# A change to a kernel

A Trainium2 kernel in Tile. Each change is traced through the code before it is run; then its result is given, and at the end why.

## The inputs

From the reference program:

~~~python
D_MODEL = 1024
BATCH = 1
SEQ = 1024
DEPTH = 2
GRID_W = 64
CTX_LEN = 256
N_MOD = 6
EPS = 1e-6
ROPE_THETA = 10000.0
BLOCK = 128
CONV_DIM = 512
MLA_HEADS = 8
MLA_Q_LORA = 256
MLA_KV_LORA = 128
MLA_NOPE = 64
MLA_ROPE = 32
MLA_V = 64
SWA_HEADS = 16
SWA_KV_HEADS = 4
SWA_HEAD_DIM = 64
WINDOW = 128
N_EXPERTS = 16
EC_CAPACITY = 2
D_FF_EXPERT = 1024
AB_SPLITS = [CONV_DIM, 2 * CONV_DIM, 3 * CONV_DIM, 3 * CONV_DIM + MLA_Q_LORA, 3 * CONV_DIM + MLA_Q_LORA + MLA_KV_LORA]
AB_IN = 3 * CONV_DIM + MLA_Q_LORA + MLA_KV_LORA + MLA_ROPE
AB_OUT = CONV_DIM + MLA_HEADS * MLA_V
SWA_QKV = (SWA_HEADS + 2 * SWA_KV_HEADS) * SWA_HEAD_DIM
N_EVEN = (DEPTH + 1) // 2
N_ODD = DEPTH // 2
kernel_name = "hybrid_dit_conv_mla_swa_ecmoe"
_drawn_inputs = setup_inputs
def setup_inputs(seed: int = 0) -> dict:
    key = jax.random.key(seed)
    ks = jax.random.split(key, 32)
    nrm = jax.random.normal
    D, F, E = D_MODEL, D_FF_EXPERT, N_EXPERTS
    f32 = jnp.float32
    return {
        "x": nrm(ks[0], (BATCH, SEQ, D), f32),
        "c": nrm(ks[1], (BATCH, D), f32),
        "ctx": nrm(ks[2], (BATCH, CTX_LEN, D), f32),
        "c_ctx": nrm(ks[3], (D,), f32),
        "mod_w": nrm(ks[4], (DEPTH, D, N_MOD * D), f32) * (0.5 * D ** -0.5),
        "mod_b": nrm(ks[5], (DEPTH, N_MOD * D), f32) * 0.01,
        "norm1_g": 1.0 + 0.01 * nrm(ks[6], (DEPTH, D), f32),
        "norm2_g": 1.0 + 0.01 * nrm(ks[7], (DEPTH, D), f32),
        "ab_w_in": nrm(ks[8], (N_EVEN, D, AB_IN), f32) * D ** -0.5,
        "conv_w": nrm(ks[9], (N_EVEN, 3, CONV_DIM), f32) * 3 ** -0.5,
        "conv_b": nrm(ks[10], (N_EVEN, CONV_DIM), f32) * 0.01,
        "mla_q_norm_g": 1.0 + 0.01 * nrm(ks[11], (N_EVEN, MLA_Q_LORA), f32),
        "mla_w_uq": nrm(ks[12], (N_EVEN, MLA_Q_LORA, MLA_HEADS * (MLA_NOPE + MLA_ROPE)), f32) * MLA_Q_LORA ** -0.5,
        "mla_kv_norm_g": 1.0 + 0.01 * nrm(ks[13], (N_EVEN, MLA_KV_LORA), f32),
        "mla_w_ukv": nrm(ks[14], (N_EVEN, MLA_KV_LORA, MLA_HEADS * (MLA_NOPE + MLA_V)), f32) * MLA_KV_LORA ** -0.5,
        "ab_w_out": nrm(ks[15], (N_EVEN, AB_OUT, D), f32) * AB_OUT ** -0.5,
        "swa_w_qkv": nrm(ks[16], (N_ODD, D, SWA_QKV), f32) * D ** -0.5,
        "swa_sink": nrm(ks[17], (N_ODD, SWA_HEADS), f32) * 0.5,
        "swa_w_out": nrm(ks[18], (N_ODD, SWA_HEADS * SWA_HEAD_DIM, D), f32) * (SWA_HEADS * SWA_HEAD_DIM) ** -0.5,
        "router_w": nrm(ks[19], (DEPTH, D, E), f32) * D ** -0.5,
        "exp_w_gate": nrm(ks[20], (DEPTH, E, D, F), f32) * D ** -0.5,
        "exp_w_up": nrm(ks[21], (DEPTH, E, D, F), f32) * D ** -0.5,
        "exp_w_down": nrm(ks[22], (DEPTH, E, F, D), f32) * F ** -0.5,
        "final_g": 1.0 + 0.01 * nrm(ks[23], (D,), f32),
    }
def setup_inputs(seed=0):
    import zlib
    import numpy as np
    out = dict(_drawn_inputs(seed))
    spreads = {}
    factors = {'ctx': 8.452,
     'mod_b': 4.027,
     'norm1_g': 22.716,
     'norm2_g': 64.0,
     'conv_b': 200.0,
     'mla_q_norm_g': 200.0,
     'mla_w_uq': 10.469,
     'mla_kv_norm_g': 200.0,
     'swa_sink': 8.0,
     'final_g': 200.0,
     'c_ctx': 3.152,
     'mla_w_ukv': 3.641,
     'swa_w_qkv': 2.741,
     'swa_w_out': 2.749}
    for name, (base, spread) in spreads.items():
        noise = np.random.default_rng([zlib.crc32(name.encode()), seed]).standard_normal(out[name].shape)
        drawn = base * np.exp(spread * noise) if base else spread * noise
        out[name] = __import__('jax').numpy.asarray(drawn.astype(out[name].dtype))
    for name, factor in factors.items():
        out[name] = (out[name] * factor).astype(out[name].dtype)
    return out
~~~

## The kernel

This version passes the check below. Parts that the changes do not touch are left out, as marked.

~~~python
import numpy as np
from contextlib import ExitStack, contextmanager
import concourse.bass as bass
from concourse import mybir
from concourse._compat import with_exitstack
from concourse.masks import make_identity
F32 = mybir.dt.float32
QUEUES = {mybir.EngineType.PE, mybir.EngineType.Activation, mybir.EngineType.DVE, mybir.EngineType.Pool, mybir.EngineType.SP}
F32R = mybir.dt.float32r
BF16 = mybir.dt.bfloat16
I32 = mybir.dt.int32
U32 = mybir.dt.uint32
# ... lines 13 to 17 left out
D = 1024
NX = 1024
NC = 256
NT = NX + NC
TC = NC // 128
TX = NX // 128
TT = NT // 128
E = 16
# ... lines 26 to 56 left out
def hybrid_block_kernel(ctx, tc, A, out, dbg=None, upto=99):
# ... lines 58 to 75 left out
        bufs, banks = cur["tags"][tag]
# ... lines 77 to 104 left out
    def rstd(pool_, ss, n, dim, tag):
# ... lines 106 to 108 left out
        dve.tensor_scalar(v, ss, 1.0 / dim, EPS, op0=ALU.mult, op1=ALU.add)
        dve.tensor_scalar(y.bitcast(I32), v.bitcast(I32), -0.5, 1597463007.0, op0=ALU.mult, op1=ALU.add)
        for _ in range(3):
            dve.tensor_tensor(t, y, y, op=ALU.mult)
            dve.tensor_tensor(t, t, v, op=ALU.mult)
            dve.tensor_scalar(t, t, -0.5, 1.5, op0=ALU.mult, op1=ALU.add)
            dve.tensor_tensor(y, y, t, op=ALU.mult)
        return y
    def load_bcast(dst, src, offset, n):
        sp.dma_start(dst, _ap(src, offset, [[0, 128], [1, n]]))
# ... lines 119 to 124 left out
    def scale_rows(pool_, l, s, i, g):
        t = mod_bcast(pool_, l, s, i, f"A{i}_{s}")
        dve.scalar_tensor_tensor(t, t, 1.0, g, op0=ALU.add, op1=ALU.mult)
# ... lines 128 to 169 left out
    def layer0_mixer():
        rs = ExitStack()
        with sbuf("l0h") as hp, psum("l0p", A=(4, 1), B=(2, 1), C=(2, 1)):
            hT = [[hp.tile([128, 8, 256], F32R, name=f"hT{g}_{i}") for i in range(2)] for g in range(5)]
            with sbuf("l0x") as xp:
                ssx = xp.tile([128, TT], F32, name="ssx")
# ... lines 176 to 178 left out
                for t in range(TT):
                    xt = xp.tile([128, D], F32, tag="xt", bufs=TT, name="xt")
                    sp.dma_start(xt, A["xin"][t * 128:(t + 1) * 128, :])
                    xts.append(xt)
                ng = xp.tile([128, D], F32, name="ng")
                load_bcast(ng, A["norm1_g"], 0, D)
                A1, B1 = {}, {}
                for s in (1, 0):
                    A1[s] = scale_rows(xp, 0, s, 1, ng)
                    B1[s] = mod_bcast(xp, 0, s, 0, f"B1_{s}")
                rx = {}
                for t in range(TT):
                    s = 1 if t < TC else 0
                    h = xp.tile([128, D], F32, tag="h", bufs=2, name="h")
                    act.activation(h, xts[t], AF.Square, accum_out=ssx[:, t:t + 1])
                    if t % 2:
                        rx[t - 1] = rstd(xp, ssx[:, t - 1:t + 1], 2, D, "rx")
                for t in range(TT):
# ... lines 197 to 209 left out
            with sbuf("l0w") as wp:
# ... lines 211 to 218 left out
                        raw = wp.tile([128, 4, n], F32, tag="raw", bufs=2, name="raw")
                        sp.dma_start(raw, A["w_in"][kk * 512:(kk + 1) * 512, c0:c0 + n].rearrange("(k p) c -> p k c", p=128))
                        h_ = wp.tile([128, 4, n], F32R, tag="wh", bufs=3, name="wh")
# ... lines 222 to 226 left out
                for j in range(4):
# ... lines 228 to 240 left out
                    for g in range(5):
                        sl = slice(g * 256, (g + 1) * 256)
# ... lines 243 to 245 left out
                    for zo, yo, n in zc:
                        yy = y[:, yo:yo + n]
                        dve.tensor_scalar(yy, z[:, zo - 1:zo - 1 + n], cw[:, j, 0:1], None, op0=ALU.mult)
                        dve.scalar_tensor_tensor(yy, z[:, zo:zo + n], cw[:, j, 1:2], yy, op0=ALU.mult, op1=ALU.add)
                        dve.scalar_tensor_tensor(yy, z[:, zo + 1:zo + 1 + n], cw[:, j, 2:3], yy, op0=ALU.mult, op1=ALU.add)
                    for g in range(5):
                        sl = slice(g * 256, (g + 1) * 256)
                        dve.scalar_tensor_tensor(y[:, sl], y[:, sl], cw[:, j, 3:4], proj(0, g), op0=ALU.add, op1=ALU.mult)
# ... lines 254 to 271 left out
                load_bcast(glat[:, :256], A["mla_q_norm_g"], 0, 256)
                load_bcast(glat[:, 256:], A["mla_kv_norm_g"], 0, 128)
# ... lines 274 to 277 left out
                for t in range(TT):
# ... lines 279 to 286 left out
                    ss = wp.tile([128, 2], F32, tag="ssl", bufs=2, name="ssl")
                    act.activation(junk, p[:, :256], AF.Square, accum_out=ss[:, 0:1])
                    act.activation(junk[:, :128], p[:, 256:384], AF.Square, accum_out=ss[:, 1:2],
                                   scale=float(np.sqrt(2.0)))
                    r = rstd(wp, ss, 2, 256, "rl")
# ... lines 292 to 310 left out
                    ts = slice(t * 128, (t + 1) * 128)
# ... lines 312 to 317 left out
        with sbuf("l0a") as ap_:
            qtok = [ap_.tile([128, 8, 96], F32, name=f"qtok{t}") for t in range(TT)]
            V = [ap_.tile([128, 8, 2, 64], F32R, name=f"V{t}") for t in range(TT)]
            wk = [ap_.tile([128, 512], F32R, name=f"wk{i}") for i in range(2)]
            with sbuf("l0q") as qp, psum("l0v", A=(4, 1)):
# ... lines 323 to 336 left out
                for t in range(TT):
                    ts = slice(t * 128, (t + 1) * 128)
# ... lines 339 to 344 left out
                    for c in range(2):
# ... lines 346 to 349 left out
                        act.activation(qt[:, c * 4:(c + 1) * 4, :], p.rearrange("p (h d) -> p h d", d=96), AF.Copy, scale=sc)
# ... lines 351 to 362 left out
                if "q0" in dbg:
                    for t in range(TT):
# ... lines 365 to 369 left out
            with sbuf("l0b") as bp, psum("l0s", S=(2, 2), M=(1, 1), T=(2, 1), O=(1, 1)):
                qT = {}
                class Pair:
# ... lines 373 to 406 left out
                    def eM(self, u):
                        nm = self.bias(u)
                        act.activation(self.P[u][:, self.nk - 256:self.nk], self.Mb[:, u * 256:u * 256 + 256], AF.Exp,
                                       bias=nm, accum_out=self.sm[u][:, 0:1])
                    def e(self, u):
                        if self.g:
                            nm = self.bias(u)
                            act.activation(self.P[u][:, :1024], self.Sb[u], AF.Exp, bias=nm, accum_out=self.sm[u][:, 1:2])
# ... lines 415 to 419 left out
                    def T(self, u, c):
# ... lines 421 to 429 left out
                        us = slice(u * 128, (u + 1) * 128)
# ... lines 431 to 460 left out
                class Head:
                    def K(self, h, j):
# ... lines 463 to 474 left out
                        if j in (1, 3, 4):
                            t0 = {1: 0, 3: 4, 4: 8}[j]
                            n = min(4, TT - t0)
# ... lines 478 to 480 left out
                            ts = slice(t0 * 128, (t0 + n) * 128)
# ... lines 482 to 493 left out
                with tc.manual_schedule():
# ... lines 495 to 515 left out
    class Weights:
# ... lines 517 to 530 left out
            self.raws = [r for r in self.raws[self.turn:] + self.raws[:self.turn] if r[0] is not pool_]
            self.turn = 0
        def tile(self, shape):
            p, bufs = self.raws[self.turn]
            self.turn = (self.turn + 1) % len(self.raws)
            return p.tile(shape, F32, tag="raw", bufs=bufs, name="raw")
        def load(self, n=1):
            for src in self.todo[:n]:
                raw = self.tile([128, src.shape[0] // 128, src.shape[1]])
                sp.dma_start(raw, src.rearrange("(k p) f -> p k f", p=128))
                self.raw.append(raw)
            del self.todo[:n]
        def parts(self, raw, eng=None):
            wh, wl = [self.split.tile(list(raw.shape), F32R, tag=t, bufs=4, name=t) for t in ("wh", "wl")]
            act.copy(wh, raw)
            (eng or dve).tensor_sub(wl, raw, wh.bitcast(F32))
            return raw, wh, wl
        def convert(self, n, eng=None):
            for _ in range(n):
                self.ready.append(self.parts(self.raw.pop(0), eng))
        def get(self):
            if not self.ready:
                if not self.raw:
                    self.load()
                self.convert(1)
            return self.ready.pop(0)
    class OutWeights:
        def __init__(self, name, w_dram, bufs):
            self.st = ExitStack()
            self.pool = self.st.enter_context(sbuf(name))
            self.w_dram, self.bufs, self.raw = w_dram, bufs, []
            self.close = self.st.close
        def load(self, n):
            for c in range(len(self.raw), n):
                raw = self.pool.tile([128, 2, D], F32, tag="raw", bufs=self.bufs, name="raw")
                sp.dma_start(raw, self.w_dram[c * 256:(c + 1) * 256, :].rearrange("(k p) f -> p k f", p=128))
                self.raw.append(raw)
        def get(self, c):
            self.load(c + 1)
            return self.raw[c]
    class Out:
        def __init__(self, l, w_out, res_x, res_c, h2x_, acc_x_, W, wp):
            self.l, self.w_out, self.W, self.wp = l, w_out, W, wp
            self.src = lambda t: res_c(t) if t < TC else res_x(t - TC)
            self.acc = lambda t: (acc_c.rearrange("(t j) n -> t (j n)", j=4)[t * 128:(t + 1) * 128, :] if t < TC
                                  else acc_x_[(t - TC) * 128:(t - TC + 1) * 128, :])
            self.h2 = lambda t: (h2c[t * 128:(t + 1) * 128, :] if t < TC else h2x_[(t - TC) * 128:(t - TC + 1) * 128, :])
            self.wh, self.wl, self.mods, self.lg = [], [], {}, {}
            self.rr = {s: wp.tile([128, TX], F32, name=f"rr{s}") for s in range(2)}
        def weights(self, c):
            _, h_, l_ = self.W.parts(self.w_out.get(c))
            self.wh.append(h_)
            self.wl.append(l_)
        def gate(self, s):
# ... lines 585 to 599 stand in the diff
            self.i = t if t < TC else t - TC
        def load_y(self):
            self.yT = self.wp.tile([128, 8, 128], F32, tag="yT", bufs=2, name="yT")
            sp.dma_start(self.yT, yTd[:, :, self.t * 128:self.t * 128 + 128].rearrange("k p t -> p k t"))
        def load_x(self):
            self.xt = self.wp.tile([128, D], F32, tag="xt", bufs=2, name="xt")
            sp.dma_start(self.xt, self.o.src(self.t))
        def hi(self):
            self.yh, self.yl = [self.wp.tile([128, 8, 128], F32R, tag=n, bufs=2, name=n) for n in ("yh", "yl")]
            act.copy(self.yh, self.yT)
        def lo(self):
            dve.tensor_sub(self.yl, self.yT, self.yh.bitcast(F32))
        def M(self, n, ks):
            o, ns = self.o, slice(n * 512, (n + 1) * 512)
            if 0 in ks:
                self.pp[n] = bank("A", "pw")
            for k in ks:
                for a, b in ((self.yh, o.wl), (self.yh, o.wh), (self.yl, o.wh)):
                    pe.matmul(self.pp[n], a[:, k], b[k // 2][:, k % 2, ns], start=(k == 0 and b is o.wl),
                              stop=(k == 7 and a is self.yl))
                    yield
        def xn(self, n):
            if n == 0:
                self.x = self.wp.tile([128, D], F32, tag="xn", bufs=2, name="xn")
                self.ss = self.wp.tile([128, 2], F32, tag="ss", bufs=2, name="ss")
            ns = slice(n * 512, (n + 1) * 512)
            dve.tensor_tensor(self.x[:, ns], self.pp[n], self.o.mods[self.s][0][:, ns], op=ALU.mult)
            dve.tensor_add(self.x[:, ns], self.x[:, ns], self.xt[:, ns])
# ... lines 628 to 637 stand in the diff
            dve.tensor_scalar(v, self.ss[:, 0:1], self.ss[:, 1:2], D * EPS, op0=ALU.add, op1=ALU.add)
            dve.tensor_scalar(y.bitcast(I32), v.bitcast(I32), -0.5, 1597463007.0, op0=ALU.mult, op1=ALU.add)
            c = 1.0
            for _ in range(3):
                dve.scalar_tensor_tensor(t, y, v, y, op0=ALU.mult, op1=ALU.mult)
                dve.scalar_tensor_tensor(y, t, -3.0 / (c * c), y, op0=ALU.add, op1=ALU.mult)
# ... lines 644 to 649 stand in the diff
            dve.tensor_add(self.h, self.h, self.o.mods[self.s][2])
        def store(self):
            sp.dma_start(self.o.h2(self.t), self.h)
        def T(self, b):
            self.pt[b] = bank("B", "pxT")
            for j in range(4):
                pe.transpose(self.pt[b][:, j * 128:(j + 1) * 128], self.x[:, (b * 4 + j) * 128:(b * 4 + j + 1) * 128], ident)
        def copy(self, b):
            if b == 0:
                self.xT = self.wp.tile([128, 8, 128], F32, tag="xT", bufs=1, name="xT")
            act.copy(self.xT[:, b * 4:b * 4 + 4, :], self.pt[b].rearrange("p (k t) -> p k t", t=128))
        def R(self):
            lg = self.o.lg
            if self.s not in lg:
                lg[self.s] = bank("C", "lg")
            c0 = self.i * E
            for k in range(8):
                pe.matmul(lg[self.s][:, c0:c0 + E], self.xT[:, k], router[self.o.l, self.s][0][:, k], start=k == 0, stop=k == 7)
    def mixer_out(l, w_out, res_x, res_c, h2x_, acc_x_, routed, W):
        with sbuf("ow") as wp, psum("owp", A=(4, 1), B=(2, 1), C=(2, 1)), tc.manual_schedule(engines=QUEUES):
            o = Out(l, w_out, res_x, res_c, h2x_, acc_x_, W, wp)
            tiles = [OutTile(o, t) for t in list(range(TC, TT)) + ([0, 1] if l == 0 else [])]
            def run(g):
                for _ in g:
                    pass
            def take(g, n):
                for _ in range(n):
                    next(g, None)
            tiles[0].load_y()
# ... lines 679 to 685 stand in the diff
            tiles[0].hi()
            tiles[0].lo()
            for c in range(1, 4):
                o.weights(c)
            def steps(j):
                x, y, z = tiles[j], tiles[j - 1] if j else None, tiles[j + 1] if j + 1 < len(tiles) else None
                if j + 2 < len(tiles):
                    tiles[j + 2].load_y()
                if y:
                    y.xn(1)
                    y.keep()
                    y.sq(1)
                if z:
                    z.load_x()
                    if z.s not in o.mods:
                        o.gate(z.s)
                m0, m1 = x.M(0, range(8)), x.M(1, range(8))
                if j == 0:
                    for k in range(0, 8, 2):
                        yield from x.M(0, range(k, k + 2))
                        yield from x.M(1, range(k, k + 2))
                    x.xn(0)
                    x.sq(0)
                    z.hi()
                    z.lo()
                    x.T(0)
                    x.copy(0)
                    return
                for _ in range(9):
# ... lines 715 to 721 stand in the diff
                    yield
                y.R()
# ... lines 724 to 730 stand in the diff
                for _ in range(9):
                    next(m1)
# ... lines 733 to 758 stand in the diff
                    W.load(W.first)
            if l == 0:
                rest = steps(8)
                take(rest, 15)
                def more():
                    yield from rest
                    yield from steps(9)
                    yield from last(tiles[9])
            else:
                rest = last(tiles[7])
                next(rest)
                def more():
                    yield from rest
            fill = more()
            for _ in route_x(wp, o.lg[0], o.rr[0], l, tk, routed):
# ... lines 774 to 782 stand in the diff
            pool.dma_start(dbg[f"xm{l}"][NC:], acc_x_)
    def load_routers(tag, l, ss):
        with sbuf("rtr") as p:
            rw = p.tile([128, 8, E], F32, name="rw")
            sp.dma_start(rw, A["router_w"][l].rearrange("(k p) e -> p k e", p=128))
            for s in ss:
                rows = p.tile([24, 128], F32, tag="rrow", bufs=2, name="rrow")
                for i, r in enumerate((mod_row(l, s, 4), A["norm2_g"][l], mod_row(l, s, 3))):
                    sp.dma_start(rows[i * 8:i * 8 + 8, :], r.rearrange("(k p) -> k p", p=128))
                pc = bank(tag, "prc")
                pe.transpose(pc[:, :24], rows, ident[:24, :24])
                c = p.tile([128, 3, 8], F32, tag="rcol", bufs=2, name="rcol")
                act.copy(c, pc[:, :24].rearrange("p (r k) -> p r k", k=8))
                dve.scalar_tensor_tensor(c[:, 0], c[:, 0], 1.0, c[:, 1], op0=ALU.add, op1=ALU.mult)
                ra = rp.tile([128, 8, E], F32, tag="rA", bufs=2, name="rA")
                dve.tensor_tensor(ra, rw, c[:, 0].unsqueeze(2).to_broadcast([128, 8, E]), op=ALU.mult)
                pb = bank(tag, "prb")
                for k in range(8):
                    pe.matmul(pb[:, :E], c[:, 2, k:k + 1].to_broadcast([128, 128]), rw[:, k], start=k == 0, stop=k == 7)
                rb = rp.tile([128, E], F32, tag="rB", bufs=2, name="rB")
                act.copy(rb, pb[:, :E])
                router[l, s] = ra, rb
    def softmax_experts(wp, lg, rr, nt, l, s):
        W = [128, nt, E]
        lv = lg[:, :nt * E].rearrange("p (t e) -> p t e", e=E)
        m = wp.tile([128, nt], F32, tag=f"rm{s}", name="rm")
        aff = wp.tile(W, F32, tag=f"raff{s}", name="raff")
        dve.tensor_tensor(aff, lv, rr[:, :nt].unsqueeze(2).to_broadcast(W), op=ALU.mult)
        yield
        dve.tensor_tensor(aff, aff, router[l, s][1].unsqueeze(1).to_broadcast(W), op=ALU.add)
        yield
        dve.reduce_max(m, aff, axis=AX.X)
        yield
        dve.tensor_tensor(aff, aff, m.unsqueeze(2).to_broadcast(W), op=ALU.subtract)
        act.activation(aff, aff, AF.Exp)
        yield
        dve.reduce_sum(m, aff, axis=AX.X)
        yield
        dve.reciprocal(m, m)
        yield
        dve.tensor_tensor(aff, aff, m.unsqueeze(2).to_broadcast(W), op=ALU.mult)
        yield
        return aff
    def route_ctx(wp, lg, rr):
        cap = 2 * NC // E
        g = softmax_experts(wp, lg, rr, TC, 0, 1)
        while True:
            try:
                next(g)
            except StopIteration as done:
                aff = done.value
                break
        work = [wp.tile([E, NC], F32, tag="cwork", bufs=2, name="work") for i in range(2)]
        p = bank("B", "paf")
        for j in range(TC):
            pe.transpose(p[:E, j * 128:(j + 1) * 128], aff[:, j, :], ident)
        act.copy(work[0], p[:E, :NC])
        val = wp.tile([E, cap], F32, name="cval")
        ids = wp.tile([E, cap], U32, name="cids")
        for r in range(cap // 8):
            rs8 = slice(r * 8, r * 8 + 8)
            w, w2 = work[r % 2], work[(r + 1) % 2]
            dve.max(val[:, rs8], w)
            if r < cap // 8 - 1:
                dve.match_replace(w2, val[:, rs8], w, -1.0)
            dve.max_index(ids[:, rs8], val[:, rs8], w)
        idf = wp.tile([E, cap], F32, name="cidf")
        dve.tensor_copy(idf, ids)
        p = bank("B", "pidx")
        gi = rp.tile([128, E], I32, tag="cgi", name="cgi")
        gv = rp.tile([128, E], F32, tag="cgv", name="cgv")
        gg = rp.tile([128, 4], I32, tag="cgg", name="cgg")
        for j in range(4):
            js = slice(32 * j, 32 * j + 32)
            pe.matmul(p[js, :E], idf, ident[:E, :E], start=True, stop=True)
            pe.matmul(p[js, E:2 * E], val, ident[:E, :E], start=True, stop=True)
        for j in range(4):
            js = slice(32 * j, 32 * j + 32)
            dve.tensor_scalar(gi[js, :], p[js, :E], 4.0, float(j), op0=ALU.mult, op1=ALU.add)
            dve.tensor_copy(gg[js, :], p[js, j:E:4])
        dve.tensor_copy(gv, p[:, E:2 * E])
        return gi, gv, gg
    def route_x(wp, lg, rr, l, tk, routed):
        aff = yield from softmax_experts(wp, lg, rr, TX, l, 0)
# ... lines 867 to 872 left out
        for r in range(16):
            rs8 = slice(r * 8, r * 8 + 8)
# ... lines 875 to 884 left out
        dve.tensor_scalar(pair[:, :, 1].bitcast(I32), ids, tk[:, 417:418], None, op0=ALU.add)
# ... lines 886 to 927 left out
        dve.tensor_scalar(cm, val, tc_, None, op0=ALU.is_gt, op1=ALU.add, accum_out=g)
        yield
        dve.tensor_scalar(cm, val, tc_, None, op0=ALU.is_equal, op1=ALU.add, accum_out=q)
# ... lines 931 to 934 left out
        dve.tensor_scalar(x1, p[:, 0:1], -1.0, 128.0, op0=ALU.mult, op1=ALU.add)
# ... lines 936 to 945 left out
        dve.scalar_tensor_tensor(ind, p[:, 144:256], -2048.0, ind, op0=ALU.add, op1=ALU.mult)
# ... lines 947 to 953 left out
            gp = rp.tile([128, 2], F32, tag="gp", bufs=4, name="gp")
            pool.indirect_dma_start(out=gp, out_offset=None, in_=lists[l],
                                    in_offset=bass.IndirectOffsetOnAxis(ap=flat[:, e:e + 1], axis=0))
            return gp[:, 1:2].bitcast(I32), gp[:, 0:1]
        routed[0] = look_up
    def load_gates2(l, p):
        cg2 = None
        g2 = mod_bcast(p, l, 0, 5, "g2")
        if l == 0:
            cg2 = p.tile([128, 256], F32, name="cg2")
            for j in range(4):
                sp.dma_start(cg2[32 * j:32 * j + 32, :],
                             modr[0, 1, 5 * D + j * 256:5 * D + (j + 1) * 256].partition_broadcast(32))
        return g2, cg2
    class Last:
        def __init__(self, p):
            self.pool = p
            self.pick = p.tile([128, NX], F32R, name="pick")
            self.idf = p.tile([128, 1], F32, name="idf")
            self.yh, self.yl = [p.tile([128, D], F32R, name=n) for n in ("lyh", "lyl")]
        def choose(self, gi, tokens):
            load_bcast(tokens, A["tokens"], 0, NX)
            pool.tensor_copy(self.idf, gi)
            pool.tensor_scalar(self.pick, tokens, self.idf, None, op0=ALU.is_equal)
        def spread(self, t, tag):
            pp = []
            for n in range(2):
                ns = slice(n * 512, (n + 1) * 512)
                p = bank(tag, "plast")
                pe.matmul(p, self.pick[:, t * 128:(t + 1) * 128], self.yl[:, ns], start=True, stop=False)
                pe.matmul(p, self.pick[:, t * 128:(t + 1) * 128], self.yh[:, ns], start=False, stop=True)
                pp.append(p)
            return pp
    def moe(l, h2x_, acc_x_, routed, W, gates2, extra, last, then=None):
        gi, gv = {}, {}
        with sbuf("moe") as mp, psum("mop", A=(4, 1), B=(2, 1), C=(2, 1)):
            g2, cg2 = gates2
            if l == 0:
                cgi, cgv, cgg = routed[1]
            def prep(e):
                xg = mp.tile([128, D], F32, tag="xg", bufs=2, name="xg")
                gi[e], gv[e] = routed[0](e)
                pool.indirect_dma_start(out=xg, out_offset=None, in_=h2x_,
                                        in_offset=bass.IndirectOffsetOnAxis(ap=gi[e], axis=0))
                xh = mp.tile([128, 8, 128], F32R, tag="xh", bufs=2, name="xh")
                xl = mp.tile([128, 8, 128], F32R, tag="xl", bufs=2, name="xl")
                for b, p in enumerate(transposes8(xg)):
                    bs = slice(b * 4, b * 4 + 4)
                    hilo(xh[:, bs, :], xl[:, bs, :], p.rearrange("p (k t) -> p k t", t=128))
                return xh, xl
            def prep_ctx(e):
                cx = mp.tile([128, D], F32, tag="cx", name="cx")
                pool.indirect_dma_start(out=cx, out_offset=None, in_=h2c,
                                        in_offset=bass.IndirectOffsetOnAxis(ap=cgg[:, e // 4:e // 4 + 1], axis=0))
                cT = mp.tile([128, 8, 128], F32, tag="cT", bufs=1, name="cT")
                for b, p in enumerate(transposes8(cx)):
# ... lines 1010 to 1017 stand in the diff
                hh, hl = [], []
                if l == 0:
                    chT = mp.tile([128, 8, 32], F32, tag="chT", bufs=2, name="chT")
                for n in range(2):
                    pg, pu = bank("A", "pg"), bank("A", "pu")
                    pcg = bank("C", "pcg")[:, :256] if l == 0 else None
                    for c in range(2):
                        gr, gh, gl = W.get()
                        ur, uh, ul = W.get()
                        for j in range(4):
                            k = c * 4 + j
                            pe.matmul(pg, xh[:, k], gl[:, j], start=k == 0, stop=False)
                            pe.matmul(pg, xh[:, k], gh[:, j], start=False, stop=False)
                            pe.matmul(pu, xh[:, k], ul[:, j], start=k == 0, stop=False)
                            pe.matmul(pu, xh[:, k], uh[:, j], start=False, stop=False)
                            pe.matmul(pg, xl[:, k], gh[:, j], start=False, stop=k == 7)
                            pe.matmul(pu, xl[:, k], uh[:, j], start=False, stop=k == 7)
                        if l == 0:
                            for j in range(4):
                                k = c * 4 + j
                                for q in range(4):
                                    w = (gr, ur)[q // 2]
                                    pe.matmul(pcg[q * 32:q * 32 + 32, :], cT[:, k, es], w[:, j, (q % 2) * 256:(q % 2) * 256 + 256],
                                              start=k == 0, stop=k == 7)
                    sil = mp.tile([128, 512], F32, tag="sil", bufs=2, name="sil")
                    hid = mp.tile([128, 512], F32, tag="hid", bufs=2, name="hid")
                    act.activation(sil, pg, AF.Silu)
                    dve.tensor_tensor(hid, sil, pu, op=ALU.mult)
                    (p,) = transposes8(hid, 4)
                    hh.append(mp.tile([128, 4, 128], F32R, tag="hh", bufs=4, name="hh"))
                    hl.append(mp.tile([128, 4, 128], F32R, tag="hl", bufs=4, name="hl"))
                    hilo(hh[n], hl[n], p.rearrange("p (k t) -> p k t", t=128))
                    if l == 0:
                        csl = mp.tile([64, 256], F32, tag="csl", bufs=1, name="csl")
                        cuc = mp.tile([64, 256], F32, tag="cuc", bufs=1, name="cuc")
                        act.copy(cuc, pcg[64:128, :])
                        act.activation(csl, pcg[:64, :], AF.Silu)
                        dve.tensor_tensor(csl, csl, cuc, op=ALU.mult)
                        p = bank("B", "pct")
                        for j in range(2):
                            pe.transpose(p[:, j * 64:(j + 1) * 64], csl[:, j * 128:(j + 1) * 128], ident[:64, :64])
                        act.copy(chT[:, n * 4:n * 4 + 4, :].rearrange("p (c j) t -> p j c t", j=2),
                                 p[:, :128].rearrange("p (j c t) -> p j c t", j=2, c=2))
                if e == E - 1:
                    last.choose(gi[e], mp.tile([128, NX], F32, tag="xg", bufs=2, name="tokens"))
                if e + 1 < E:
                    xT = prep(e + 1)
                    if l == 0 and (e + 1) % 4 == 0:
                        cT = prep_ctx(e + 1)
                wd = [W.get() for _ in range(4)]
                if e == E - 1 and then:
                    then()
                def down():
                    pd = [bank("C", "pd") for _ in range(2)]
                    for k in range(8):
                        w = wd[k // 2]
                        for n in range(2):
                            ns = slice(n * 512, (n + 1) * 512)
                            pe.matmul(pd[n], hh[k // 4][:, k % 4], w[2][:, k % 2, ns], start=k == 0, stop=False)
                            pe.matmul(pd[n], hh[k // 4][:, k % 4], w[1][:, k % 2, ns], start=False, stop=False)
                        for n in range(2):
                            ns = slice(n * 512, (n + 1) * 512)
                            pe.matmul(pd[n], hl[k // 4][:, k % 4], w[1][:, k % 2, ns], start=False, stop=k == 7)
                    yo = mp.tile([128, D], F32, tag="yo", bufs=1, name="yo")
                    for n in range(2):
                        ns = slice(n * 512, (n + 1) * 512)
                        dve.scalar_tensor_tensor(yo[:, ns], pd[n], gv[e], g2[:, ns], op0=ALU.mult, op1=ALU.mult)
                        if e == E - 1:
                            hilo(last.yh[:, ns], last.yl[:, ns], yo[:, ns])
                    if e < E - 1:
                        pool.indirect_dma_start(out=acc_x_, out_offset=bass.IndirectOffsetOnAxis(ap=gi[e], axis=0),
                                                in_=yo, in_offset=None, compute_op=ALU.add)
                def down_ctx():
# ... lines 1091 to 1097 left out
                    pool.indirect_dma_start(out=acc_c, out_offset=bass.IndirectOffsetOnAxis(ap=cgi[:, e:e + 1], axis=0),
                                            in_=yc, in_offset=None, compute_op=ALU.add)
# ... lines 1100 to 1107 left out
            W.less(mp)
    def layer1_mixer(st1, last, load_qkv, w_qkv, cols, x_first):
        with sbuf("l1w") as wp, psum("l1p", A=(4, 1), B=(2, 1), C=(2, 1)):
# ... lines 1111 to 1114 left out
                    wh.append(wp.tile([128, 1536], F32R, tag="wh", bufs=8, name="wh1"))
# ... lines 1116 to 1120 left out
            class Tile:
                def __init__(self, t):
                    self.t, self.s, self.pp = t, 1 if t < TC else 0, {}
                    self.rows = slice((t - TC) * 128, (t - TC + 1) * 128)
# ... lines 1125 to 1142 left out
                def add(self):
                    if not self.s:
                        for n in range(2):
                            ns = slice(n * 512, (n + 1) * 512)
                            dve.tensor_add(self.xt[:, ns], self.pl[n], self.xt[:, ns])
                        sp.dma_start(x1[self.rows, :], self.xt)
                    if "xo0" in dbg:
                        pool.dma_start(dbg["xo0"][self.t * 128:(self.t + 1) * 128, :], self.xt)
                def sq(self):
                    self.xr = wp.tile([128, D], F32, tag="xr", bufs=2, name="xr")
                    self.ss = wp.tile([128, 1], F32, tag="ss", bufs=3, name="ss")
                    act.activation(self.xr, self.xt, AF.Square, accum_out=self.ss)
                def norm(self):
                    r = rstd(wp, self.ss, 1, D, "r")
                    act.activation(self.xr, self.xt, AF.Copy, scale=r[:, 0:1])
# ... lines 1158 to 1161 left out
                def parts(self):
                    for b in range(2):
                        bs = slice(b * 4, b * 4 + 4)
                        h = wp.tile([128, 4, 128], F32, tag="h", bufs=2, name="h")
                        for k in range(4):
                            act.activation(h[:, k], self.pt[b][:, k * 128:(k + 1) * 128], AF.Identity,
                                           scale=cols[:, 2 + self.s, b * 4 + k:b * 4 + k + 1],
# ... lines 1169 to 1171 left out
                def M(self, steps, *cols_):
                    if 0 in steps:
                        for c in cols_:
                            self.pp[c] = bank("A", "pqkv")
                    for k in steps:
                        for c in cols_:
                            cc = slice(c * 512, (c + 1) * 512)
                            mm3(self.pp[c], self.hh[:, k], self.hl[:, k], wh[k][:, cc], wl[k][:, cc], k == 0, k == 7)
# ... lines 1180 to 1190 left out
                def kv(self):
                    ks = wp.tile([128, 2, 4, 64], F32, tag="ks", bufs=2, name="ks")
                    act.copy(ks, self.pp[2].rearrange("p (i h d) -> p i h d", i=2, d=64))
                    rows = slice(self.t * 128, (self.t + 1) * 128)
# ... lines 1195 to 1201 left out
                def q(self, c):
# ... lines 1203 to 1206 left out
                    self.rope(self.qs[:, c * 8:(c + 1) * 8, :], self.pp[c].rearrange("p (h d) -> p h d", d=64), 8, 2)
                    if c == 1:
                        sp.dma_start(qd[self.rows, :], self.qs.rearrange("p h d -> p (h d)"))
            tiles = [Tile(t) for t in (2, 3, 4, 5, 6, 7, 8, 0, 9, 1)]
            with tc.manual_schedule(engines=QUEUES):
                x, y = tiles[:2]
                for z in tiles[:4]:
# ... lines 1214 to 1217 left out
                x.add()
# ... lines 1219 to 1222 left out
                x.norm()
# ... lines 1224 to 1231 left out
                y.add()
# ... lines 1233 to 1236 left out
                y.norm()
# ... lines 1238 to 1240 left out
                for j in range(TT):
                    x = tiles[j]
                    x1_, x2 = tiles[j + 1:j + 2], tiles[j + 2:j + 3]
# ... lines 1244 to 1249 left out
                    for y in tiles[j + 4:j + 5]:
# ... lines 1251 to 1259 left out
                    if j:
                        x.M(range(8), 2)
                        tiles[j - 1].q(1)
                    for y in x2:
                        y.add()
                        y.sq()
                        y.norm()
# ... lines 1267 to 1279 left out
        with sbuf("l1a") as ap_, sbuf("l1k", side="right") as kp, psum("l1s", S=(2, 2), B=(2, 1), O=(1, 1), R=(1, 1)):
            kT = [ap_.tile([128, 4, NT], F32R, name=f"k1T{i}") for i in range(2)]
            V = []
            for t in range(TT):
# ... lines 1284 to 1292 left out
                ts = slice(t * 128, (t + 1) * 128)
# ... lines 1294 to 1304 left out
            load_bcast(sinkb, A["swa_sink"], 0, 16)
# ... lines 1306 to 1315 left out
            class Unit:
# ... lines 1317 to 1351 left out
                def e(self, h):
                    P = self.P[h] = ap_.tile([128, 640], F32, tag="P", bufs=5, name="P1")
                    act.activation(P[:, :self.nk], self.Sb[h][:, NC:NC + self.nk], AF.Exp, bias=self.nm[:, h:h + 1],
                                   accum_out=self.sm[:, h:h + 1])
# ... lines 1356 to 1419 left out
            with tc.manual_schedule():
# ... lines 1421 to 1440 left out
    with ExitStack() as st:
        raws = st1.enter_context(sbuf("raw0", side="right"))
        split = st.enter_context(sbuf("split0", side="right"))
        W = Weights(0, [(raws, 5)] * 5, split)
        W.first = 5
        gates2 = load_gates2(0, split)
        routed = {}
        mixer_out(0, pre, lambda t: A["xin"][NC + t * 128:NC + (t + 1) * 128, :],
                  lambda t: A["xin"][t * 128:(t + 1) * 128, :], h2x, acc_x, routed, W)
# ... lines 1450 to 1455 left out
        for s in range(2):
            dve.scalar_tensor_tensor(cols[:, 2 + s], cols[:, 2 + s], 1.0, cols[:, 4], op0=ALU.add, op1=ALU.mult)
# ... lines 1458 to 1460 left out
            raw = raws.tile([128, 1536], F32, tag="raw", bufs=5, name="raw1")
# ... lines 1462 to 1466 left out
            raw = raws.tile([128, 2, D], F32, tag="raw", bufs=5, name="x_first")
# ... lines 1468 to 1471 left out
        moe(0, h2x, acc_x, routed, W, gates2, 2, last, ahead)
# ... lines 1473 to 1477 left out
    with ExitStack() as st:
        ring = st.enter_context(sbuf("ring1", side="right"))
        W = Weights(1, [(ring, 3)] * 3 + [(pre.pool, 4)] * 4, ring)
        W.first = 7
        gates2 = load_gates2(1, ring)
        routed = {}
        mixer_out(1, pre, lambda t: x1[t * 128:(t + 1) * 128, :], None, h2x1, acc_x1, routed, W)
        with sbuf("fin") as fp:
            last = Last(fp)
            moe(1, h2x1, acc_x1, routed, W, gates2, 2, last)
            with psum("finp", F=(8, 1)):
                xts = []
                for t in range(0, TX, 2):
                    x2 = W.tile([128, 2, D])
                    pool.dma_start(x2, acc_x1[t * 128:(t + 2) * 128, :].rearrange("(t p) n -> p t n", p=128))
                    xts += [x2[:, 0], x2[:, 1]]
                both = W.tile([128, 2, D])
                fg, junk = both[:, 0], both[:, 1]
                load_bcast(fg, A["final_g"], 0, D)
                ss = fp.tile([128, TX], F32, name="ss")
                r = {}
                for t in range(TX):
                    for n, p in enumerate(last.spread(t, "F")):
                        ns = slice(n * 512, (n + 1) * 512)
                        dve.tensor_add(xts[t][:, ns], p, xts[t][:, ns])
                    act.activation(junk, xts[t], AF.Square, accum_out=ss[:, t:t + 1])
                    if t % 4 == 3:
                        r[t // 4] = rstd(fp, ss[:, t - 3:t + 1], 4, D, "r")
                for t in range(TX):
                    rt = r[t // 4][:, t % 4:t % 4 + 1]
                    if t % 4 == 1:
                        act.activation(xts[t], xts[t], AF.Copy, scale=rt)
# ... lines 1510 to 1525 left out
def _layout(i):
# ... lines 1527 to 1529 left out
    for n in ("mod_w", "mod_b", "norm1_g", "norm2_g", "router_w", "exp_w_gate", "exp_w_up", "exp_w_down", "final_g"):
# ... lines 1531 to 1553 left out
    same = e[:, None] == e[None, :]
# ... lines 1555 to 1563 left out
    arrays, A = {}, {}
    for name, a in _layout({k: np.asarray(v) for k, v in inputs.items()}).items():
        arrays[f"in_{name}_dram"] = a
        A[name] = nc.dram_tensor(f"in_{name}_dram", a.shape, mybir.dt.from_np(a.dtype), kind="ExternalInput").ap()
# ... lines 1568 to 1572 left out
~~~

## The check

Each version is built for the chip and then run in the instruction-level simulator with its race detector on. The run must end, and the outputs must be finite and agree with the reference within bounds. A version can fail by a data race, a semaphore race, a deadlock, NaN or inf, wrong values, a read of memory that it has not written, or a refusal by the build. The simulator fills memory that was never written with NaN and refuses most reads of bytes that still belong to an earlier tile. Tile gives a tile its slot at its first write; tiles of one tag take their slots in the order in which the code first writes them, while other ready work may be reordered; a deadlock over slots is found when the kernel is built. The race detector takes semaphore waits and drains, with what follows from them, as order. Queue order serves between TensorE's matmuls and transposes, except in the row-tile case below; on another engine it does not order a compute instruction's write after an earlier compute instruction's read, whatever the distance. It also counts as data races, when nothing orders them, two engines on one PSUM bank and 32-partition quadrant, reads included; two matmuls from different row tiles of one tiling mode into one bank and quadrant; and two Pool instructions in which different Q7 cores both read or both write the same 16 partitions, the cores being counted from each operand's start partition. A wait on an engine's compute instruction covers its earlier compute instructions. Most reads of SBUF or PSUM bytes last written under another tensor's name are refused, padding included.

## Change 1, to the kernel above

~~~diff
--- before.py
+++ after.py
@@ -585,15 +585,16 @@
             g1 = self.wp.tile([128, D], F32, tag="g1", bufs=2 - self.l, name="g1")
             sp.dma_start(g1, mod_row(self.l, s, 2).partition_broadcast(128))
             self.mods[s] = [g1]
-        def scale(self, s):
-            ng = self.wp.tile([128, D], F32, tag="h2", bufs=2, name="ng2")
-            load_bcast(ng, A["norm2_g"], self.l * D, D)
+        def scale_load(self, s):
+            self.ng = self.wp.tile([128, D], F32, tag="h2", bufs=2, name="ng2")
+            load_bcast(self.ng, A["norm2_g"], self.l * D, D)
             for i, n in ((4, "A2"), (3, "B2")):
                 r = self.wp.tile([128, D], F32, tag=n, name=n)
                 sp.dma_start(r, mod_row(self.l, s, i).partition_broadcast(128))
                 self.mods[s].append(r)
+        def scale(self, s):
             A2 = self.mods[s][1]
-            dve.scalar_tensor_tensor(A2, A2, 1.0, ng, op0=ALU.add, op1=ALU.mult)
+            dve.scalar_tensor_tensor(A2, A2, 1.0, self.ng, op0=ALU.add, op1=ALU.mult)
     class OutTile:
         def __init__(self, o, t):
             self.o, self.wp, self.t, self.s, self.pp, self.pt = o, o.wp, t, 1 if t < TC else 0, {}, {}
@@ -628,10 +629,7 @@
         def keep(self):
             sp.dma_start(self.o.acc(self.t), self.x)
         def sq(self, n):
-            if n == 0:
-                self.h = self.wp.tile([128, D], F32, tag="h2", bufs=2, name="h2")
-            ns = slice(n * 512, (n + 1) * 512)
-            act.activation(self.h[:, ns], self.x[:, ns], AF.Square, accum_out=self.ss[:, n:n + 1])
+            act.activation(self.pp[n], self.x[:, n * 512:(n + 1) * 512], AF.Square, accum_out=self.ss[:, n:n + 1])
         def norm(self):
             r = self.o.rr[self.s][:, self.i:self.i + 1]
             v, y, t = [self.wp.tile([128, 1], F32, tag=n, bufs=2, name=n) for n in ("nv", "ny", "nt")]
@@ -644,6 +642,7 @@
                 c = -0.5 * c ** 3
             dve.tensor_scalar(r, y, c * float(D) ** 0.5, None, op0=ALU.mult)
         def mul(self):
+            self.h = self.wp.tile([128, D], F32, tag="h2", bufs=2, name="h2")
             dve.scalar_tensor_tensor(self.h, self.x, self.o.rr[self.s][:, self.i:self.i + 1], self.o.mods[self.s][1],
                                      op0=ALU.mult, op1=ALU.mult)
         def add(self):
@@ -679,7 +678,7 @@
             tiles[0].load_x()
             o.gate(0)
             tiles[1].load_y()
-            o.scale(0)
+            o.scale_load(0)
             tk = wp.tile([128, 418], F32, name="tk")
             sp.dma_start(tk, A["route"])
             o.weights(0)
@@ -715,7 +714,8 @@
                     next(m0)
                     yield
                 y.T(1)
-                y.norm()
+                if not y.s:
+                    y.norm()
                 y.copy(1)
                 for _ in range(5):
                     next(m0)
@@ -724,7 +724,10 @@
                 yield
                 if z:
                     z.hi()
-                y.mul()
+                if not y.s:
+                    if j == 1:
+                        o.scale(0)
+                    y.mul()
                 yield from m0
                 x.xn(0)
                 x.sq(0)
@@ -733,26 +736,28 @@
                     yield
                 x.T(0)
                 x.copy(0)
-                y.add()
-                y.store()
-                if y.t == TT - 1 and x.s:
-                    o.scale(1)
                 if z:
                     z.lo()
+                if not y.s:
+                    y.add()
+                    y.store()
+                    if x.s:
+                        o.scale_load(1)
                 yield from m1
             def last(y):
                 y.xn(1)
                 y.keep()
                 y.sq(1)
                 y.T(1)
-                y.norm()
+                if not y.s:
+                    y.norm()
                 y.copy(1)
                 y.R()
                 yield
-                y.mul()
-                y.add()
-                y.store()
-                yield
+                if not y.s:
+                    y.mul()
+                    y.add()
+                    y.store()
             for j in range(8):
                 run(steps(j))
                 if j == 1:
@@ -774,9 +779,16 @@
                 next(fill, None)
             run(fill)
             W.load(4)
-            W.convert(4, pool)
+            W.convert(2, pool)
             if l == 0:
+                for y in tiles[8:]:
+                    y.norm()
                 routed[1] = route_ctx(wp, o.lg[1], o.rr[1])
+                o.scale(1)
+                for y in tiles[8:]:
+                    y.mul()
+                    y.add()
+                    y.store()
         if f"xm{l}" in dbg:
             if l == 0:
                 pool.dma_start(dbg["xm0"][:NC], acc_c.rearrange("(t j) n -> t (j n)", j=4))
@@ -1010,8 +1022,9 @@
                     act.copy(cT[:, b * 4:b * 4 + 4, :], p.rearrange("p (k t) -> p k t", t=128))
                 return cT
             W.more([(mp, extra)] * extra)
-            xT = prep(0)
-            cT = prep_ctx(0) if l == 0 else None
+            with tc.manual_schedule(engines=QUEUES):
+                xT = prep(0)
+                cT = prep_ctx(0) if l == 0 else None
             for e in range(E):
                 xh, xl = xT
                 es = slice((e % 4) * 32, (e % 4) * 32 + 32)
~~~

### Trace

1. Hunks in order.
 - a) `scale` splits: `scale_load` allocates `self.ng` (tag `h2`, 2 bufs) and loads `A2`, `B2`. `scale` keeps only the DVE op.
 - b) `sq` writes its squares to `self.pp[n]` (PSUM tag A) instead of `self.h`.
 - c) `mul` now allocates `self.h` (tag `h2`).
 - d) The start calls `o.scale_load(0)`.
 - e) In `steps`, `norm`, `mul`, `add` and `store` run only for `not y.s`. `o.scale(0)` runs at j == 1 and `scale_load(1)` at the switch to ctx tiles.
 - f) `last` gets the same guards and loses its final yield.
 - g) At the end `W.convert(2, pool)` replaces 4. The ctx tiles' `norm` goes before `route_ctx`; `scale(1)`, `mul`, `add` and `store` go after it, all behind `W.load(4)`.
 - h) `prep(0)` and `prep_ctx(0)` go under `manual_schedule(engines=QUEUES)`.

2. Hunk b: is an ACT write into `pp[n]` legal and ordered? The bank is [128, 512] and is used for fp32 matmul sums. The Trainium skill's PSUM page lets ScalarE write 4-byte dtypes there. `xn(n)` reads `pp[n]` on DVE first, and `sq` reads the `x` written by that same DVE chain, so the ACT write follows the read. The accumulator output stays in SBUF `ss`. The next user of the bank begins with `start=(k == 0 and b is o.wl)`, which overwrites.
 Tag A has 4 banks and each tile takes two. At step j, `m0` needs the bank of `pp[0]` of tile j-2, whose `sq(0)` was issued in step j-2; `m1` needs that of `pp[1]` of tile j-2, whose `sq(1)` was issued at the start of step j-1. No circular wait arises here.

3. Hunks a, c, d: the order on tag `h2` (2 slots).
 - First trips: ng(0) takes slot 0. At j = 1, `o.scale(0)` reads it, then h of tile 0 takes slot 1. At j = 2, h of tile 1 takes slot 0, whose reader `scale(0)` is already issued.
 - Middle: h of tile 4 is the sixth allocation and takes slot 1 after the store of tile 2.
 - Last: h of tile 7 takes slot 0 in step 8. ng(1) takes slot 1 after the store of tile 6. h of tile 8 takes slot 0 after the store of tile 7, and h of tile 9 takes slot 1 after `scale(1)` has read ng(1).
 A2 and B2 for s = 1 are loaded after `mul` and `add` of tile 7. `mods[1]` exists, because `o.gate(z.s)` runs at j = 7 for tiles[8]. The tag order closes.

4. Hunk e: does `route_x` still get `rr[0]` and `lg[0]` complete? `take(rest, 15)` passes nine yields, then `T(1)`, `norm`, `copy(1)`, five yields, `R` and the fifteenth yield. Tile 7 has s = 0, so its norm and logits are issued. For l = 1, `next(rest)` on `last(tiles[7])` stops after `R`, and the remainder runs `mul`, `add` and `store`. This closes.

5. Hunk g, data: are the ctx tiles' `ss` and `x` still held? Tags `ss` and `xn` have 2 bufs, and tiles 8 and 9 are the last two users. `norm` writes `rr[1]` columns 0 and 1 before `route_ctx` reads `rr[:, :2]`. `lg[1]` is filled by both `R` calls. The values are right if the instructions can run.

6. Hunk g, queue order. On SP the program order is now: the DMAs of `W.load(4)`, then `sp.dma_start(self.o.h2(self.t), self.h)` for tiles 8 and 9, writing `h2c`. All of this stands inside `mixer_out`'s `with ... tc.manual_schedule(engines=QUEUES)`, and QUEUES contains SP, so the code order is SP's order. Question: can the loads finish before the stores are needed?
 For l = 0, `W = Weights(0, [(raws, 5)] * 5, split)`, so every entry of the rotation is the same tag `raw` with 5 slots. `W.load(W.first)` with first = 5 fills all five. `W.load(4)` makes loads 6 to 9, and load 6 needs the slot of raw 1.

7. Who releases raw 1? `parts` reads it with `act.copy(wh, raw)` and the subtraction, but it returns `raw, wh, wl`. In `moe`, `gr, gh, gl = W.get()` takes the first ready triple, so raw 1 is `gr` at e = 0, n = 0, c = 0. For l == 0 it is an operand of `pe.matmul(pcg[...], cT[:, k, es], w[:, j, ...])`, with `w = (gr, ur)[q // 2]`. Raw 1 is therefore free only after those ctx matmuls, whatever number `convert` is given.

8. What do those matmuls need? `cT = prep_ctx(0)`: the Pool gather `pool.indirect_dma_start(out=cx, ..., in_=h2c, ...)`, then transposes and copies. The gather reads `h2c`, whose rows are written by the stores of tiles 8 and 9. Those stores are the new SP instructions behind load 6. The cycle is:
 - load 6 waits for raw 1's release;
 - the release waits for the `pcg` matmuls;
 - the matmuls wait for `cT`, hence for the gather from `h2c`;
 - the gather waits for the ctx stores;
 - the stores stand behind load 6 on SP.
 A sequencer that reads its instructions in order cannot issue the stores past a blocked load.

9. Does anything break the cycle? The old code stored both ctx tiles from `steps(9)` and `last(tiles[9])`, which `run(fill)` drained ahead of `W.load(4)`, so loads 6 to 9 could wait for `moe` harmlessly. Now `steps(9)` and `last` skip `store` when `y.s` is set, so no earlier copy of those rows is written. Moving from `convert(4)` to `convert(2)` frees no raw slot. No other user of tag `raw` in `raws` intervenes: the `raw1` and `x_first` tiles come later and take more slots. If the gather did not wait for the stores it would read unwritten rows, but Tile tracks that dependency.

10. Remaining, hunk h: the manual order for the first `prep` puts the Pool gather of `h2x_` ahead of the ctx gather. `h2x` stores precede the loads on SP, so that part closes. Layer 1 has no ctx tiles, hence no such stores.

11. Weighing: the PSUM scratch write, the `h2` slot order and the deferred norm all close. The SP order closes a loop through raw slot 1 on every schedule that keeps the manual order. The forecast is a deadlock over slots, found when the kernel is built.

Verdict before the run: it deadlocks (chance of passing: 8 in 100).

### Result

The version deadlocked.

~~~text
DeadlockException: Deadlock detected!
Tile raw_8854 (needed by I-8855, InstDMACopy from kernel.py::540) is waiting for a slot of tag 'raw' (without tag= or offset=, a tile's tag is its name) of pool 'raw0' (bufs=5); all of that tag's slots are held by raw_7864, raw_7866, raw_7868, raw_7870, raw_7872.
Tile wh_9181 (needed by I-9183, InstTensorCopy from kernel.py::545) is waiting for a slot of tag 'wh' (without tag= or offset=, a tile's tag is its name) of pool 'split0' (bufs=4); all of that tag's slots are held by wh_8862, wh_8866, wh_9108, wh_9112.
Tile gp_10501 (needed by I-10504, InstDMACopy from kernel.py::967) is waiting for a slot of tag 'gp' (without tag= or offset=, a tile's tag is its name) of pool 'route' (bufs=4); all of that tag's slots are held by gp_10100, gp_9023, gp_9300, gp_9699.
If the tiles on a line above must be live at the same time, raise bufs= for their tag or give some of them another tag.
  line 1582, in kernel: with _tile.TileContext(nc) as tc:
~~~

## Trying a fix

Steps 6 to 9 found it. `raw_8854` is load 6, first of `W.load(4)`; `raw_7864` to `raw_7872` are the five first loads. The waits on `wh_9181` and `gp_10501` follow. The ctx stores must precede those loads on SP; layer 1 has no ctx stores.

~~~diff
--- before.py
+++ after.py
@@ -779,5 +779,4 @@
                 next(fill, None)
             run(fill)
-            W.load(4)
             W.convert(2, pool)
             if l == 0:
@@ -790,4 +789,5 @@
                     y.add()
                     y.store()
+            W.load(4)
         if f"xm{l}" in dbg:
             if l == 0:
~~~

The stores of tiles 8 and 9 now stand ahead of load 6 on SP, so the gather from `h2c`, `cT` and the `pcg` matmuls can run and release raw 1. `W.convert(2, pool)` needs only raws already loaded, five or seven of them. No tile or byte is added. The left-out lines and the manually ordered first `prep` could still hide a second fault, but the message shows waits that all follow from load 6. Chance of passing: 84 in 100.

The patched version passed the check.

The run confirms the move in the simulator, not on a chip; its two hunks were tested only together. It cures the fault for the check and keeps the whole change. In layer 0 it rules out no order that could run, as load 6 could not precede those stores. The call could perhaps also follow `mixer_out`; that was not run, and lines after that call are left out. "the message shows waits that all follow from load 6" is too strong: the message lists waits without linking them.

## Why change 1 failed

Under `tc.manual_schedule(engines=QUEUES)` the code order is SP's order, so a load whose slot is freed only by work that needs a store must not precede that store on SP. The rule comes from the code and the message confirms the blocked load. Before the change, `steps(9)` and `last(tiles[9])` had issued the ctx stores by the end of `run(fill)`, ahead of `W.load(4)`.

On a chip. The build stops while the instructions are being ordered, so no program exists and nothing reaches a chip.

The trace in hindsight. Steps 6 to 9 decided it and hold. The message confirms the blocked load and its five holders; the remaining links come from the code.

Step 10's "so that part closes" concerns only the SP order and holds there. The trace's chain does not explain why `wh_8862`, which the `pcg` matmuls do not read, was still held. Tiles of `ow` left unreleased behind the same stores are a likely reason, which the message does not name. The patched version keeps the PSUM scratch write, the `h2` order and the late norm of steps 2 to 5, and passes in the simulator. The `raw1` and `x_first` order in step 9 rests partly on left-out lines.

To carry over. When a store is moved later inside a manually ordered queue, check each prefetch now ahead of it: whether its slot is released only by work that needs the stored data. Count the readers of the original tile too, since converting it may not free it.
